# A change to a kernel

A Trainium2 kernel in Tile. Each change is traced through the code before it is run; then its result is given, and at the end why.

## The inputs

From the reference program:

~~~python
D_MODEL = 2048
BATCH = 1
SEQ = 512
DEPTH = 2
CHUNK = 64
N_MIXERS = 2
Q_BLOCK = 128
MLA_HEADS = 16
QK_NOPE = 128
QK_ROPE = 64
V_HEAD = 128
Q_LORA = 512
KV_LORA = 512
ROPE_THETA = 10000.0
MLA_QK = QK_NOPE + QK_ROPE
MLA_WIDTH = MLA_HEADS * V_HEAD
MLA_IN = Q_LORA + KV_LORA + QK_ROPE + MLA_WIDTH
ML_HEADS = 8
ML_QK = 128
ML_V = 256
ML_QK_WIDTH = ML_HEADS * ML_QK
ML_WIDTH = ML_HEADS * ML_V
CONV_W = 4
ML_IN = 2 * ML_QK_WIDTH + 2 * ML_WIDTH + 2 * ML_HEADS + ML_WIDTH
ALPHA = (2 * DEPTH) ** 0.25
BETA = (8 * DEPTH) ** -0.25
EPS = 1e-6
kernel_name = 'hybrid_mla_mlstm_deepnorm'
_drawn_inputs = setup_inputs
def setup_inputs(seed: int = 0) -> dict:
    key = jax.random.key(seed)
    ks = jax.random.split(key, 20)
    n_a = (DEPTH + N_MIXERS - 1) // N_MIXERS
    n_b = DEPTH // N_MIXERS
    def nrm(k, shape, scale):
        return jax.random.normal(k, shape, jnp.float32) * scale
    x = nrm(ks[0], (BATCH, SEQ, D_MODEL), 1.0)
    offsets = jax.random.randint(ks[1], (BATCH, 1), 0, 4096, dtype=jnp.int32)
    positions = offsets + jnp.arange(SEQ, dtype=jnp.int32)[None, :]
    mla_w_in = nrm(ks[2], (n_a, D_MODEL, MLA_IN), D_MODEL ** -0.5)
    mla_q_norm = 1.0 + nrm(ks[3], (n_a, Q_LORA), 0.02)
    mla_w_qb = nrm(ks[4], (n_a, Q_LORA, MLA_HEADS * MLA_QK), Q_LORA ** -0.5)
    mla_kv_norm = 1.0 + nrm(ks[5], (n_a, KV_LORA), 0.02)
    mla_w_kvb = nrm(ks[6], (n_a, KV_LORA, MLA_HEADS * (QK_NOPE + V_HEAD)), KV_LORA ** -0.5)
    mla_w_out = nrm(ks[7], (n_a, MLA_WIDTH, D_MODEL), BETA * MLA_WIDTH ** -0.5)
    ml_w_in = nrm(ks[8], (n_b, D_MODEL, ML_IN), D_MODEL ** -0.5)
    ml_conv_w = nrm(ks[9], (n_b, CONV_W, 2 * ML_QK_WIDTH), CONV_W ** -0.5)
    ml_conv_b = nrm(ks[10], (n_b, 2 * ML_QK_WIDTH), 0.02)
    i_bias = nrm(ks[11], (n_b, ML_HEADS), 0.1)
    f_bias = jnp.linspace(3.0, 6.0, ML_HEADS, dtype=jnp.float32)[None, :] + nrm(ks[12], (n_b, ML_HEADS), 0.1)
    ml_gate_b = jnp.concatenate([i_bias, f_bias], axis=-1)
    ml_head_norm = 1.0 + nrm(ks[13], (n_b, ML_WIDTH), 0.02)
    ml_w_out = nrm(ks[14], (n_b, ML_WIDTH, D_MODEL), BETA * ML_WIDTH ** -0.5)
    ln_w = 1.0 + nrm(ks[15], (DEPTH, D_MODEL), 0.02)
    ln_b = nrm(ks[16], (DEPTH, D_MODEL), 0.02)
    return {'x': x, 'positions': positions,
            'mla_w_in': mla_w_in, 'mla_q_norm': mla_q_norm, 'mla_w_qb': mla_w_qb,
            'mla_kv_norm': mla_kv_norm, 'mla_w_kvb': mla_w_kvb, 'mla_w_out': mla_w_out,
            'ml_w_in': ml_w_in, 'ml_conv_w': ml_conv_w, 'ml_conv_b': ml_conv_b,
            'ml_gate_b': ml_gate_b, 'ml_head_norm': ml_head_norm, 'ml_w_out': ml_w_out,
            'ln_w': ln_w, 'ln_b': ln_b}
def setup_inputs(seed=0):
    import zlib
    import numpy as np
    out = dict(_drawn_inputs(seed))
    spreads = {}
    factors = {'mla_q_norm': 8.0, 'mla_kv_norm': 8.0, 'ml_conv_b': 8.0, 'ml_head_norm': 8.0}
    for name, (base, spread) in spreads.items():
        noise = np.random.default_rng([zlib.crc32(name.encode()), seed]).standard_normal(out[name].shape)
        drawn = base * np.exp(spread * noise) if base else spread * noise
        out[name] = __import__('jax').numpy.asarray(drawn.astype(out[name].dtype))
    for name, factor in factors.items():
        out[name] = (out[name] * factor).astype(out[name].dtype)
    return out
~~~

## The kernel

This version passes the check below. Parts that the changes do not touch are left out, as marked.

~~~python
import math
from contextlib import ExitStack
import concourse.bass as bass
import concourse.tile as tile
from concourse import mybir
from concourse._compat import with_exitstack
from concourse.masks import make_identity
F32 = mybir.dt.float32
F32R = mybir.dt.float32r
I32 = mybir.dt.int32
AF = mybir.ActivationFunctionType
ALU = mybir.AluOpType
AX = mybir.AxisListType
P = 128
D_MODEL = 2048
SEQ = 512
KT = D_MODEL // P
NTB = SEQ // P
EPS = 1e-6
ALPHA = 4.0 ** 0.25
H0 = 16
NOPE = 128
ROPE = 64
LORA = 512
QK = NOPE + ROPE
Z0 = 2 * LORA + ROPE
H1 = 8
DK = 128
DV = 256
O_K = H1 * DK
O_V = 2 * H1 * DK
O_O = O_V + H1 * DV
O_G = O_O + H1 * DV
O_Z = O_G + 2 * H1
N_H, N_V, N_T, N_E, N_E2 = 52, 12, 16, 3, 3
N_RAW, N_HL = 3, 3
MAGIC = 12582912.0
TWO_PI = 2.0 * math.pi
# ... lines 39 to 48 left out
        self.gen, self.ready, self.done, self.free = gen, ready, False, False
class Ahead:
    def __init__(self, makers, ahead):
        self.makers, self.ahead, self.items = makers, ahead, []
    def __len__(self):
        return len(self.makers)
    def __getitem__(self, i):
        while len(self.items) < min(i + 1 + self.ahead, len(self.makers)):
            self.items.append(self.makers[len(self.items)]())
        return self.items[i]
class Kern:
    def __init__(self, ctx, tc):
        self.tc, self.nc = tc, tc.nc
        pool = lambda name, **kw: ctx.enter_context(tc.tile_pool(name=name, bufs=1, **kw))
        self.const = pool("const")
        self.wp = pool("wp")
        self.sb = pool("sb")
        self.psp = pool("psp", space=bass.MemoryType.PSUM)
        self.dram = pool("dram", space=bass.MemoryType.DRAM)
        self.n = 0
        self.clk = 0.0
# ... lines 70 to 75 stand in the diff
        return t
    def start(self, gen):
        t = Task(gen, self.clk)
        t.free = True
        self.active.append(t)
        self._run(t)
        return t
    def _run(self, t):
        try:
            t.ready = next(t.gen) + self.clk
        except StopIteration:
            t.done = True
            self.active.remove(t)
    def tick(self):
        while True:
            while self.queue and sum(not t.free for t in self.active) < self.width and self.queue[0].ready <= self.clk:
                self.active.append(self.queue.pop(0))
            due = [t for t in self.active if t.ready <= self.clk]
            if not due:
                return
            self._run(min(due, key=lambda t: t.ready))
    def finish(self, t):
        while not t.done:
            if t not in self.active and sum(not a.free for a in self.active) < self.width:
                self.active.append(self.queue.pop(0))
                continue
            self._run(t if t in self.active else self.active[0])
    def name(self, s):
        self.n += 1
        return f"{s}{self.n}"
    def h(self, dt=F32):
        return self.sb.tile([P, SEQ], dt, tag="h", bufs=N_H, name=self.name("h"))
    def v(self, dt=F32):
        return self.sb.tile([P, 516], dt, tag="v", bufs=N_V, name=self.name("v"))
    def t(self, dt=F32):
        return self.sb.tile([P, SEQ], dt, tag="t", bufs=N_T, name=self.name("t"))
    def e(self, dt=F32):
        return self.sb.tile([P, SEQ], dt, tag="e", bufs=N_E, name=self.name("e"))
    def e2(self):
        return self.sb.tile([P, 256], F32, tag="e2", bufs=N_E2, name=self.name("e2"))
    def acc(self):
        return self.psp.tile([P, SEQ], F32, tag="acc", bufs=4, name=self.name("acc"))
    def ps(self):
        return self.psp.tile([P, SEQ], F32, tag="ps", bufs=4, name=self.name("ps"))
    def small(self, w=1, bufs=8):
        return self.const.tile([P, w], F32, tag=f"s{w}", bufs=bufs, name=self.name("s"))
# ... lines 122 to 125 left out
    def split(self, src, hi, lo):
        a = self.nc.scalar.copy(hi, src)
        b = self.nc.vector.tensor_tensor(lo, src, hi.bitcast(F32), op=ALU.subtract)
        return a, b
    def weights(self, src):
        shape = list(src.shape)
        n = math.prod(shape[1:])
        raw = self.wp.tile([P, 1024], F32, tag="raw", bufs=N_RAW, name=self.name("raw"))
        hi = self.wp.tile([P, 1024], F32R, tag="whi", bufs=N_HL, name=self.name("whi"))
        lo = self.wp.tile([P, 1024], F32R, tag="wlo", bufs=N_HL, name=self.name("wlo"))
        if len(shape) == 3:
            view = lambda a: a[:, :n].rearrange("p (k c) -> p k c", k=shape[1])
            self.nc.sync.dma_start(view(raw), src)
        else:
            view = lambda a: a[:, :n].rearrange("p (k h c) -> p k h c", k=shape[1], h=shape[2])
# ... lines 141 to 147 left out
    def tp(self, out, in_, ident):
# ... lines 149 to 152 left out
    def mm3(self, out, a, b, start, stop):
        self.mm(out, a[0], b[0], start, False)
        self.mm(out, a[0], b[1], False, False)
        self.mm(out, a[1], b[0], False, stop)
    def gemm_b(self, w, row0, col0, x, ncol=2, kts=4):
        nk = len(x)
        out = [self.acc() for _ in range(ncol)]
        for k0 in range(0, nk, kts):
            src = w[row0 + k0 * P : row0 + (k0 + kts) * P, col0 : col0 + ncol * P]
            wh, wl = self.weights(src.rearrange("(k p) c -> p k c", p=P))
            for j in range(ncol):
                js = slice(j * P, (j + 1) * P)
                for k in range(kts):
                    kk = k0 + k
                    self.mm3(out[j], (wh[:, k, js], wl[:, k, js]), x[kk], kk == 0, kk == nk - 1)
                    if k % 2:
                        self.tick()
        return out
    def gemm_a(self, w, col0, x, toks, last=1):
        nk = len(x)
        out = {tb: self.acc() for tb in toks}
        units = []
        for k0 in range(0, nk, 2):
            src = w[k0 * P : (k0 + 2) * P, col0 : col0 + 512]
            src = src.rearrange("(k p) c -> p k c", p=P)
            if nk - 2 * last <= k0 < nk - 2 * N_HL:
                raw = self.wp.tile([P, 1024], F32, tag="raw", bufs=N_RAW, name=self.name("raw"))
                raw = raw.rearrange("p (k c) -> p k c", k=2)
                self.nc.sync.dma_start(raw, src)
                wk = [(self.h(F32R), self.h(F32R)) for _ in range(2)]
                for k in range(2):
                    self.split(raw[:, k], *wk[k])
            else:
                wh, wl = self.weights(src)
                wk = [(wh[:, k], wl[:, k]) for k in range(2)]
            units += [(k0 + k, x[k0 + k], wk[k]) for k in range(2)]
            if nk - 2 * last <= k0 < nk - 2:
                continue
            for i, tb in enumerate(toks):
                s = slice(tb * P, (tb + 1) * P)
                for kk, (xh, xl), wk in units:
                    self.mm3(out[tb], (xh[:, s], xl[:, s]), wk, kk == 0, kk == nk - 1)
                self.tick()
            units = []
        return out
    def rsqrt_small(self, a, w=1):
        nc = self.nc
        y = self.small(w)
        nc.gpsimd.tensor_tensor(y, a, self.mhalf[:, :w], op=ALU.pow)
        return self.newton(y, a, self.small(w), nc.vector)
    def newton(self, y, a, t, eng):
        eng.tensor_tensor(t, y, y, op=ALU.mult)
        eng.tensor_tensor(t, t, a, op=ALU.mult)
# ... lines 206 to 211 stand in the diff
        self.ident = c.tile([P, P], F32, name="ident")
        make_identity(nc, self.ident)
        self.ones = c.tile([P, P], F32, name="ones")
        nc.gpsimd.memset(self.ones, 1.0)
        self.mhalf = c.tile([P, 4], F32, name="mhalf")
        nc.gpsimd.memset(self.mhalf, -0.5)
        self.half_pi = c.tile([P, 1], F32, name="half_pi")
        nc.gpsimd.memset(self.half_pi, math.pi / 2)
        warm = c.tile([P, 1], F32, name="warm")
        nc.scalar.copy(warm, self.half_pi)
    def params(self, rope_c, q_norm, kv_norm, conv_w, conv_b, head_norm, gate_b, ln_w, ln_b):
# ... lines 223 to 226 left out
        rows = self.e()
        loads = [(conv_w[0].rearrange("j (c p) -> (j c) p", p=P), 64), (conv_b[0].rearrange("(c p) -> c p", p=P), 16),
                 (head_norm[0].rearrange("(c p) -> c p", p=P), 16), (ln_w[0].rearrange("(c p) -> c p", p=P), 16),
                 (ln_b[0].rearrange("(c p) -> c p", p=P), 16)]
        r0 = 0
        for src, n in loads:
# ... lines 233 to 236 left out
        tp = self.ps()
# ... lines 238 to 243 left out
        self.head_norm = lambda vt: par[:, 80 + vt : 81 + vt]
# ... lines 245 to 251 left out
    def rope_tables(self, positions):
        nc, V = self.nc, self.nc.vector
# ... lines 254 to 259 left out
        two = _pieces(TWO_PI, (12, 12))
# ... lines 261 to 274 left out
        nc.scalar.activation(sin, x, AF.Sin, scale=self.rope_c[:, 1:2])
        V.scalar_tensor_tensor(q, x, -1.0, x, op0=ALU.mult, op1=ALU.max)
        nc.scalar.activation(cos, q, AF.Sin, bias=self.half_pi[:, 0:1], scale=-1.0)
# ... lines 278 to 288 left out
    def load_x(self, x):
        nc = self.nc
        def get(kt):
# ... lines 292 to 294 left out
            tp = self.ps()
            for tb in range(NTB):
                self.tp(tp[:, tb * P : (tb + 1) * P], s3[:, tb], self.ident)
            hi, lo = self.h(F32R), self.h(F32R)
# ... lines 299 to 326 left out
    def mla(self, x, positions, w_in, w_qb, w_kvb, load_params):
# ... lines 328 to 330 left out
        def lora(col0, first):
            ps = [self.acc() for _ in range(4)]
            for k0 in range(0, KT, 2):
                wk = []
                for n in (1, 1) if first and k0 == 0 else (2,):
                    while first and len(xT) < min(k0 + len(wk) + (1 if k0 == 0 else 2), KT):
                        xT.append(get(len(xT)))
                    src = w_in[(k0 + len(wk)) * P : (k0 + len(wk) + n) * P, col0 : col0 + LORA]
# ... lines 339 to 358 left out
        raw = self.wp.tile([P, 1024], F32, tag="raw", bufs=N_RAW, name="kr_raw")
# ... lines 360 to 363 left out
        for half in range(2):
            wt = self.wp.tile([P, 1024], F32R, tag="whi", bufs=N_HL, name=f"kr_w{half}")
            w3 = wt.rearrange("p (k c) -> p k c", c=P)
            src = r3[:, half * 8 : half * 8 + 8]
# ... lines 368 to 372 left out
        kr = self.e()
        nc.scalar.copy(kr[0:ROPE], kr_ps[ROPE:P])
        nc.vector.tensor_tensor(kr[0:ROPE], kr_ps[0:ROPE], kr[0:ROPE], op=ALU.add)
        krh, krl = self.v(F32R)[:, :SEQ], self.v(F32R)[:, :SEQ]
# ... lines 377 to 392 left out
        for grp in range(H0 // 4):
# ... lines 394 to 406 left out
            for tb in range(NTB):
                hi, lo = self.h(F32R), self.h(F32R)
                self.split(v_ps[tb], hi, lo)
                vt.append((hi, lo))
            for pair in range(2):
                ps2 = slice(4 * grp + 2 * pair, 4 * grp + 2 * pair + 2)
                def project(view, c):
# ... lines 414 to 420 left out
                    res = []
                    for j in range(2):
                        hi, lo = self.h(F32R), self.h(F32R)
                        self.split(out[j], hi, lo)
                        res.append((hi, lo))
                    return res
                kt = project(kv[:, :, ps2, 0:NOPE], ckv)
                qt = project(qv[:, :, ps2, 0:NOPE], cq)
                wh, wl = self.weights(qv[:, :, ps2, NOPE:QK])
                wh, wl = (w.rearrange("p k h c -> p k (h c)") for w in (wh, wl))
                r_ps = self.acc()
                for k in range(4):
                    self.mm3(r_ps, (wh[:, k], wl[:, k]), cq[k], k == 0, k == 3)
                self.tick()
                qr = [self.h(F32R), self.h(F32R)]
                def q_stack(r, qr=qr):
                    for j in range(2):
                        a, b = slice(64 * j, 64 * j + 64), slice(64 - 64 * j, 128 - 64 * j)
                        nc.scalar.copy(qr[j][a], r[a])
                        nc.vector.tensor_tensor(qr[j][b], r[a], qr[j][a].bitcast(F32), op=ALU.subtract)
                rot = self.start(self.rope(r_ps, P, q_stack))
                for j in range(2):
# ... lines 443 to 451 stand in the diff
            yield 1.0
        yield 1.5
        big, mid, low = self.t(), self.t(), self.t()
        pt = [mid[:, 384:512], low[:, 0:256], mid[:, 0:384], big]
        for bi in range(NTB):
            n = (bi + 1) * P
            qs = slice(bi * P, (bi + 1) * P)
            s = self.ps()
            self.mm3(s[:, :n], (q[0][:, qs], q[1][:, qs]), (k[0][:, :n], k[1][:, :n]), True, False)
            self.mm(s[:, :n], qr[:, qs], kr[0][:, :n], False, False)
            self.mm(s[:, :n], qr[:, qs], kr[1][:, :n], False, True)
            nc.vector.memset(s[0:64, n - 64 : n], -3.0e38)
            m, b, tot, r = (self.small() for _ in range(4))
            nc.vector.tensor_reduce(m, s[:, :n], AX.X, ALU.max, negate=True)
            nc.vector.tensor_scalar(b, m, scale, None, ALU.mult)
            nc.scalar.activation(pt[bi], s[:, :n], AF.Exp, bias=b, scale=scale, accum_out=tot)
            nc.vector.reciprocal(r, tot)
            nc.vector.tensor_scalar(pt[bi], pt[bi], r, None, ALU.mult)
            yield 1.3 if bi < 3 else 5.0
        hi = [self.t(F32R) for _ in range(3)]
        lo = [self.t(F32R) for _ in range(3)]
        part = lambda a: [a[0], a[1][:, 0:384], a[2][:, 0:256], a[1][:, 384:512]]
        hi, lo = part(hi), part(lo)
        for kb in range(NTB):
            tp = self.ps()
            n = (NTB - kb) * P
            for bi in range(kb, NTB):
                self.tp(tp[:, (bi - kb) * P : (bi - kb + 1) * P], pt[bi][:, kb * P : (kb + 1) * P], self.ident)
                self.clk += 0.107
            self.split(tp[:, :n], hi[kb], lo[kb])
            yield 1.2 if kb < 3 else 3.0
# ... lines 483 to 511 stand in the diff
        raw = self.wp.tile([P, 1024], F32, tag="raw", bufs=N_RAW, name="g_raw")
        r3 = raw[:, : KT * 16].rearrange("p (k c) -> p k c", c=16)
        nc.sync.dma_start(r3, w_in[:, O_G:O_Z].rearrange("(k p) c -> p k c", p=P))
        ps = self.acc()
        for half in range(2):
            wt = self.wp.tile([P, 1024], F32R, tag="whi", bufs=N_HL, name=f"g_w{half}")
            nc.gpsimd.memset(wt.bitcast(F32), 0.0)
            w4 = wt.rearrange("p (k a b c) -> p k a b c", a=2, b=2, c=32)
            src = r3[:, half * 8 : half * 8 + 8].rearrange("p k (b c) -> p k b c", c=H1)
            self.split(src, w4[:, :, 0, :, 0:H1], w4[:, :, 1, :, 0:H1])
            w3 = wt.rearrange("p (k c) -> p k c", c=P)
            for k in range(8):
                kk = half * 8 + k
                self.mm(ps, w3[:, k], x[kk][0], kk == 0, False)
                self.mm(ps, w3[:, k], x[kk][1], False, kk == KT - 1)
        return self.gate_rows(ps)
    def gate_rows(self, ps):
        nc, V = self.nc, self.nc.vector
        tmp, gi, lf = self.e(), self.h(), self.h()
        nc.scalar.activation(tmp[0:8], ps[64:72], AF.Identity, bias=self.gate_b[64:72])
# ... lines 532 to 541 left out
        V.tensor_tensor(s, s, a, op=ALU.mult)
        V.tensor_tensor(a, s, s, op=ALU.mult)
# ... lines 544 to 546 left out
        V.scalar_tensor_tensor(s, lf8, 1.0, s, op0=ALU.add, op1=ALU.mult)
        V.tensor_scalar(f, f, 0.0, None, ALU.min)
        V.scalar_tensor_tensor(lf8, s, -2.0, f, op0=ALU.mult, op1=ALU.add)
# ... lines 550 to 552 left out
        V.tensor_tensor_scan(m8, lf8, gi8, 0.0, op0=ALU.add, op1=ALU.max)
        rows = self.h()
        nc.gpsimd.memset(rows[0:64], 0.0)
        nc.scalar.activation(rows[32:40], m8, AF.Exp, scale=-1.0)
        self.R = [self.dram.tile([H1, SEQ - sb * P], F32, name=f"decay{sb}") for sb in range(NTB)]
        for sb in range(NTB):
            n = SEQ - sb * P
            ts = slice(sb * P, SEQ)
            V.tensor_tensor_scan(cum[:, :n], one[:, :n], lf8[:, ts], 0.0, op0=ALU.mult, op1=ALU.add)
            V.tensor_tensor(rows[0:8, sb * P : (sb + 1) * P], gi8[:, sb * P : (sb + 1) * P], cum[:, 0:P], op=ALU.subtract)
            c = self.t()[0:8, :n]
            V.tensor_tensor(c, cum[:, :n], m8[:, ts], op=ALU.subtract)
            nc.gpsimd.dma_start(self.R[sb], c)
        yield 40.0
# ... lines 567 to 575 stand in the diff
        V.tensor_scalar(a, ps, self.conv_w(3, ct), self.conv_b(ct), ALU.mult, ALU.add)
        for d in range(1, 4):
            V.scalar_tensor_tensor(a[:, d:], ps[:, : SEQ - d], self.conv_w(3 - d, ct), a[:, d:], op0=ALU.mult, op1=ALU.add)
        nc.scalar.activation(y, a, AF.Sigmoid)
        nc.gpsimd.tensor_tensor(a, a, y, op=ALU.mult)
# ... lines 581 to 603 stand in the diff
    def decays(self, hd):
        d = self.part([self.t() for _ in range(3)])
# ... lines 606 to 619 stand in the diff
            ss = slice(sb * P, (sb + 1) * P)
            self.mm3(s[:, :n], (k[0][:, ss], k[1][:, ss]), (q[0][:, sb * P :], q[1][:, sb * P :]), True, True)
            V.scalar_tensor_tensor(d[sb], s[:, :n], DK ** -0.5, d[sb], op0=ALU.mult, op1=ALU.mult)
            self.split(d[sb], hi[sb], lo[sb])
            yield 1.5 if sb < 3 else 1.0
        c0 = (hd % 2) * 258
        hn = {}
        def values(tb):
            hp = self.ps()
            for sb in range(tb + 1):
                blk = slice((tb - sb) * P, (tb - sb + 1) * P)
                sh, sl = hi[sb][:, blk], lo[sb][:, blk]
                vh, vl = vs[sb]
                self.mm(hp[:, 0:258], sh, vh[:, c0 : c0 + 258], sb == 0, False)
                self.mm(hp[:, 0:258], sl, vh[:, c0 : c0 + 258], False, False)
                self.mm(hp[:, 0:256], sh, vl[:, c0 : c0 + 256], False, sb == tb)
# ... lines 636 to 649 stand in the diff
                self.tp(tp[:, j * P : (j + 1) * P], hn[tb][:, j * P : (j + 1) * P], self.ident)
# ... lines 651 to 658 stand in the diff
            if tb:
                turn(tb - 1)
        yield 3.0
# ... lines 662 to 701 stand in the diff
                        mla_w_kvb, mla_w_out, ml_w_in, ml_conv_w, ml_conv_b, ml_gate_b, ml_head_norm, ml_w_out,
                        ln_w, ln_b, rope_c, out):
    K = Kern(ctx, tc)
    nc = tc.nc
    K.constants()
    params = lambda: K.params(rope_c, mla_q_norm, mla_kv_norm, ml_conv_w, ml_conv_b, ml_head_norm, ml_gate_b, ln_w, ln_b)
    n1 = K.dram.tile([SEQ, D_MODEL], F32, name="n1")
    gscr = K.dram.tile([D_MODEL, SEQ], F32, name="gscr")
    rows = lambda a, tb, cb: a[tb * P : (tb + 1) * P, cb * 512 : (cb + 1) * 512]
    g = K.mla(x, positions, mla_w_in[0], mla_w_qb[0], mla_w_kvb[0], params)
    x1 = []
    def resid0(tb, cb, t):
        nc.scalar.dma_start(t, rows(x[0], tb, cb))
    turned = {(0, 1): 0, (2, 3): 0}
    class Turned:
        def __len__(self):
            return KT
        def __getitem__(self, kt):
# ... lines 720 to 725 stand in the diff
                t = r[tb, cb]
                nc.vector.tensor_scalar(t, t, moments[tb][0], moments[tb][1], ALU.subtract, ALU.mult)
                nc.gpsimd.dma_start(rows(n1, tb, cb), t)
        yield 7.0
        t0 = toks[0] * P
        for kt in range(KT):
            if toks[0] == 0:
                x1.append((K.h(F32R), K.h(F32R)))
            tp = K.ps()
            for i, tb in enumerate(toks):
                K.tp(tp[:, i * P : (i + 1) * P], r[tb, kt // 4][:, (kt % 4) * P : (kt % 4 + 1) * P], K.ident)
                K.clk += 0.107
            y = K.e2()
            if toks[0] and kt % 2:
                nc.scalar.activation(y, tp[:, :256], AF.Identity, bias=K.lnb0(kt), scale=K.lnw0(kt))
            else:
                nc.vector.tensor_scalar(y, tp[:, :256], K.lnw0(kt), K.lnb0(kt), ALU.mult, ALU.add)
            K.split(y, x1[kt][0][:, t0 : t0 + 256], x1[kt][1][:, t0 : t0 + 256])
            turned[toks] = kt + 1
# ... lines 745 to 784 stand in the diff
            for cb in range(4):
                if cb not in ln1:
                    ln1[cb] = bcast(ln_w[1:2], cb), bcast(ln_b[1:2], cb)
                w, b = ln1[cb]
                t = r[tb, cb]
                nc.vector.scalar_tensor_tensor(t, t, moments[tb][0], w, op0=ALU.subtract, op1=ALU.mult)
# ... lines 791 to 797 stand in the diff
def _rope_constants():
    import numpy as np
    p = np.arange(P)
    freq = 10000.0 ** (-2.0 * (p % 32) / ROPE)
    return np.stack([freq, np.where(p % 64 < 32, 1.0, -1.0)], axis=1).astype(np.float32)
def kernel(**inputs):
    import numpy as _np
    import concourse.bacc as _bacc
    from concourse.bass_utils import run_bass_kernel_spmd as _run
    nc = _bacc.Bacc("TRN2", target_bir_lowering=False, num_devices=1)
    arrays, args = {}, []
    given = [(name, _np.ascontiguousarray(inputs[name])) for name in _INS] + [("rope_c", _rope_constants())]
    for name, a in given:
        arrays[f"in_{name}_dram"] = a
        args.append(nc.dram_tensor(f"in_{name}_dram", a.shape, mybir.dt.from_np(a.dtype), kind="ExternalInput").ap())
    args.append(nc.dram_tensor("out_0_dram", (1, SEQ, D_MODEL), F32, kind="ExternalOutput").ap())
# ... lines 814 to 817 left out
~~~

## The check

Each version is built for the chip and then run in the instruction-level simulator with its race detector on. The run must end, and the outputs must be finite and agree with the reference within bounds. A version can fail by a data race, a semaphore race, a deadlock, NaN or inf, wrong values, a read of memory that it has not written, or a refusal by the build. The simulator fills memory that was never written with NaN and refuses most reads of bytes that still belong to an earlier tile. Tile gives a tile its slot at its first write; tiles of one tag take their slots in the order in which the code first writes them, while other ready work may be reordered; a deadlock over slots is found when the kernel is built.

## Change 1, to the kernel above

~~~diff
--- before.py
+++ after.py
@@ -70,6 +70,7 @@
         self.order = None
         self.width = 2
         self.queue, self.active = [], []
+        self.banks = self.acc, self.ps
     def add(self, gen, delay=0.0):
         t = Task(gen, self.clk + delay)
         self.queue.append(t)
@@ -206,6 +207,97 @@
         eng.tensor_scalar(t, t, -0.5, 1.5, ALU.mult, ALU.add)
         eng.tensor_tensor(y, y, t, op=ALU.mult)
         return y
+    def combos(self, te, to, alloc):
+        G = self.nc.gpsimd
+        a11, a21, a12, a22 = te[:, 0:256], te[:, 256:512], to[:, 0:256], to[:, 256:512]
+        G.tensor_tensor(a11, a21, a11, op=ALU.subtract)
+        G.tensor_tensor(a21, a21, a22, op=ALU.add)
+        G.tensor_tensor(a22, a22, a11, op=ALU.add)
+        G.tensor_tensor(a12, a12, a22, op=ALU.subtract)
+        out = []
+        for t in (te, to):
+            hi, lo = alloc(), alloc()
+            self.split(t, hi, lo)
+            out.append((hi, lo))
+        return out
+    def quad(self, w, c0, c1, x, S, third, done):
+        nc = self.nc
+        V, G = nc.vector, nc.gpsimd
+        first, second = self.banks
+        self.banks = second, first
+        two = lambda f: [f(), f()]
+        blk = lambda kt, c: w[kt * P : (kt + 1) * P, c : c + 512]
+        half = lambda a: (a[:, 0:512], a[:, 512:1024])
+        toks = lambda a, j: tuple(v[:, j * 256 : j * 256 + 256] for v in a)
+        def raw(*src):
+            t = self.wp.tile([P, 1024], F32, tag="raw", bufs=N_RAW, name=self.name("raw"))
+            for v, a in zip(half(t), src):
+                nc.sync.dma_start(v, a)
+            return t
+        def pair():
+            return (self.wp.tile([P, 1024], F32R, tag="whi", bufs=N_HL, name=self.name("whi")),
+                    self.wp.tile([P, 1024], F32R, tag="wlo", bufs=N_HL, name=self.name("wlo")))
+        def mul(ps, a, i, hl, j):
+            for b in range(2):
+                s = slice(b * P, (b + 1) * P)
+                self.mm3(ps[b], (a[0][:, s], a[1][:, s]), (half(hl[0])[j], half(hl[1])[j]), i == 0, i == KT // 2 - 1)
+            self.tick()
+        n = KT // 2
+        p1, p3 = two(first), two(first)
+        for i in range(n):
+            t = raw(blk(2 * i, c0), blk(2 * i + 1, c1))
+            hl = pair()
+            self.split(t, *hl)
+            mul(p1, toks(x[2 * i], 0), i, hl, 0)
+            mul(p3, toks(S[i][1], 0), i, hl, 1)
+        e1 = two(self.t)
+        for b in range(2):
+            nc.scalar.copy(e1[b], p1[b])
+        e3 = [third(b, p3[b]) for b in range(2)]
+        p5, p7 = two(second), two(second)
+        t2, p6 = [], None
+        for i in range(n):
+            t = raw(blk(2 * i, c0), blk(2 * i + 1, c1))
+            b12 = self.e()
+            nc.sync.dma_start(b12, blk(2 * i, c1))
+            b11, b22 = half(t)
+            t2.append(self.t())
+            G.tensor_tensor(b22, b12, b22, op=ALU.subtract)
+            G.tensor_tensor(t2[i], b11, b22, op=ALU.subtract)
+            V.tensor_tensor(b11, b12, b11, op=ALU.subtract)
+            hl = pair()
+            self.split(t, *hl)
+            mul(p5, toks(S[i][0], 1), i, hl, 0)
+            mul(p7, toks(S[i][0], 0), i, hl, 1)
+            if i % 2:
+                hl = pair()
+                for j in range(2):
+                    self.split(t2[i - 1 + j], half(hl[0])[j], half(hl[1])[j])
+                p6 = p6 or two(first)
+                for j in range(2):
+                    mul(p6, toks(S[i - 1 + j][1], 1), i - 1 + j, hl, j)
+        u2, u5 = two(self.t), two(self.t)
+        for b in range(2):
+            V.tensor_tensor(u2[b], p6[b], e1[b], op=ALU.add)
+        for b in range(2):
+            V.tensor_tensor(u5[b], p5[b], u2[b], op=ALU.add)
+            G.tensor_tensor(e3[b], e3[b], u5[b], op=ALU.add)
+            V.tensor_tensor(u2[b], p7[b], u2[b], op=ALU.add)
+        for b in range(2):
+            done(b, 1, e3[b], None)
+            done(2 + b, 1, u5[b], p7[b])
+        p2, p4 = two(first), two(first)
+        for i in range(n):
+            t = raw(blk(2 * i + 1, c0))
+            b21, t4 = half(t)
+            G.tensor_tensor(t4, b21, t2[i], op=ALU.subtract)
+            hl = pair()
+            self.split(t, *hl)
+            mul(p2, toks(x[2 * i + 1], 0), i, hl, 0)
+            mul(p4, toks(x[2 * i + 1], 1), i, hl, 1)
+        for b in range(2):
+            done(b, 0, e1[b], p2[b])
+            done(2 + b, 0, u2[b], p4[b])
     def constants(self):
         nc = self.nc
         c = self.const
@@ -443,9 +535,10 @@
                     hh = 2 * pair + j
                     vs = [(hi[:, hh * P : (hh + 1) * P], lo[:, hh * P : (hh + 1) * P]) for hi, lo in vt]
                     i = 4 * grp + hh
-                    g[i] = g[i], self.add(self.attend(qt[j], kt[j], qr[j], (krh, krl), vs, g[i], rot))
+                    g[i] = [g[i], None]
+                    g[i][1] = self.add(self.attend(qt[j], kt[j], qr[j], (krh, krl), vs, g[i], i < H0 - 2, rot))
         return g
-    def attend(self, q, k, qr, kr, vs, g, rot):
+    def attend(self, q, k, qr, kr, vs, g, there, rot):
         nc = self.nc
         scale = QK ** -0.5
         while not rot.done:
@@ -483,29 +576,55 @@
         o = self.ps()
         for kb in range(NTB):
             self.mm3(o[:, kb * P :], vs[kb], (hi[kb], lo[kb]), kb == 0, kb == NTB - 1)
-        nc.vector.tensor_tensor(g, o, g, op=ALU.mult)
-    def out_proj(self, w_out, g, resid, finish, last=1):
-        nc = self.nc
+        z = g[0]
+        if not there:
+            g[0] = self.e()
+        nc.vector.tensor_tensor(g[0], o, z, op=ALU.mult)
+    def out_proj(self, w_out, g, S, resid, finish, last=1):
+        nc = self.nc
+        V, G = nc.vector, nc.gpsimd
         r, tasks = {}, []
         stats = {tb: self.const.tile([P, 4, 6], F32, tag="bn", bufs=4, name=self.name("bn")) for tb in range(NTB)}
-        blocks = [((0, 1, 2, 3), 0), ((0, 1, 2, 3), 1)] + [(p, c) for p in ((0, 1), (2, 3)) for c in (2, 3)]
-        for toks, cb in blocks:
+        scr = self.dram.tile([SEQ, 512], F32, name=self.name("rscr"))
+        rows = lambda tb: scr[tb * P : (tb + 1) * P, :]
+        def plain(toks, cb, last=1):
             for tb in toks:
                 t = r[tb, cb] = self.t()
                 resid(tb, cb, t)
-            out = self.gemm_a(w_out, cb * 512, g, toks, last if toks[0] == 2 and cb == 3 else 1)
+            out = self.gemm_a(w_out, cb * 512, g, toks, last)
             for tb in toks:
                 t = r[tb, cb]
-                nc.vector.scalar_tensor_tensor(t, t, ALPHA, out[tb], op0=ALU.mult, op1=ALU.add)
-                nc.vector.bn_stats(stats[tb][:, cb], t)
-            if cb == 3:
-                moments = {}
-                for tb in toks:
-                    mv, a = self.small(2, 4), self.small()
-                    nc.vector.bn_aggr(mv, stats[tb])
-                    nc.vector.tensor_scalar(a, mv[:, 1:2], EPS, None, ALU.add)
-                    moments[tb] = mv[:, 0:1], self.rsqrt_small(a)
-                tasks.append(self.add(finish(toks, r, moments)))
+                V.scalar_tensor_tensor(t, t, ALPHA, out[tb], op0=ALU.mult, op1=ALU.add)
+                V.bn_stats(stats[tb][:, cb], t)
+        plain((0, 1, 2, 3), 0)
+        for tb in range(NTB):
+            nc.sync.dma_start(rows(tb), r[tb, 0])
+        def third(b, p3):
+            t = self.t()
+            resid(b, 2, t)
+            V.scalar_tensor_tensor(t, t, ALPHA, p3, op0=ALU.mult, op1=ALU.add)
+            return t
+        def done(tb, col, t, ps):
+            if ps is not None:
+                e = self.e()
+                resid(tb, 1 + col, e)
+                V.scalar_tensor_tensor(e, e, ALPHA, ps, op0=ALU.mult, op1=ALU.add)
+                G.tensor_tensor(t, t, e, op=ALU.add)
+            V.bn_stats(stats[tb][:, 1 + col], t)
+            r[tb, 1 + col] = t
+        self.quad(w_out, 512, 1024, g, S, third, done)
+        for toks in ((0, 1), (2, 3)):
+            for tb in toks:
+                r[tb, 0] = self.t()
+                nc.scalar.dma_start(r[tb, 0], rows(tb))
+            plain(toks, 3, last if toks[0] else 1)
+            moments = {}
+            for tb in toks:
+                mv, a = self.small(2, 4), self.small()
+                V.bn_aggr(mv, stats[tb])
+                V.tensor_scalar(a, mv[:, 1:2], EPS, None, ALU.add)
+                moments[tb] = mv[:, 0:1], self.rsqrt_small(a)
+            tasks.append(self.add(finish(toks, r, moments)))
         return tasks
     def gates(self, w_in, x):
         nc = self.nc
@@ -567,9 +686,8 @@
         tp = self.ps()
         for sb in range(NTB):
             self.tp(tp[:, sb * 64 : (sb + 1) * 64], rows[0:64, sb * P : (sb + 1) * P], self.ident[0:64, 0:64])
-        gt = self.h()
-        V.tensor_copy(gt[:, 0:256], tp[:, 0:256])
-        self.gt = gt[:, 0:256].rearrange("p (s c) -> p s c", c=64)
+        self.gt = self.ones[:, 0:64].rearrange("p (s a c) -> p s a c", s=NTB, c=H1)
+        V.tensor_copy(self.gt, tp[:, 0:256].rearrange("p (s a c) -> p s a c", s=NTB, c=32)[:, :, :, 0:H1])
     def conv_silu(self, ps, ct):
         nc, V = self.nc, self.nc.vector
         a, y = self.e(), self.e()
@@ -581,23 +699,6 @@
         hi, lo = self.h(F32R), self.h(F32R)
         self.split(a, hi, lo)
         return hi, lo
-    def gate_out(self, w_in, x, hd):
-        nc, V = self.nc, self.nc.vector
-        out = []
-        o_ps = self.gemm_b(w_in, 0, O_O + hd * DV, x)
-        eo = []
-        for ps in o_ps:
-            y = self.h()
-            nc.scalar.activation(y, ps, AF.Sigmoid)
-            eo.append(y)
-        z_ps = self.gemm_b(w_in, 0, O_Z + hd * DV, x)
-        for y, ps in zip(eo, z_ps):
-            t = self.e()
-            nc.scalar.activation(t, ps, AF.Sigmoid)
-            V.tensor_tensor(t, ps, t, op=ALU.mult)
-            nc.gpsimd.tensor_tensor(y, y, t, op=ALU.mult)
-            out.append(y)
-        return out
     @staticmethod
     def part(a):
         return [a[0], a[1][:, 0:384], a[2][:, 0:256], a[1][:, 384:512]]
@@ -606,14 +707,14 @@
         for sb in range(NTB):
             self.nc.gpsimd.dma_start(d[sb], self.R[sb][hd : hd + 1, :].broadcast_to([P, SEQ - sb * P]))
         return d
-    def cell(self, hd, d, q, k, vs, gate, gscr):
+    def cell(self, hd, d, q, k, vs, gate, out, gscr):
         nc, V = self.nc, self.nc.vector
         part = self.part
         hi = part([self.t(F32R) for _ in range(3)])
         lo = part([self.t(F32R) for _ in range(3)])
         for sb in range(NTB):
             n = SEQ - sb * P
-            nc.scalar.activation(d[sb], d[sb], AF.Exp, bias=self.gt[:, sb, hd : hd + 1])
+            nc.scalar.activation(d[sb], d[sb], AF.Exp, bias=self.gt[:, sb, 0, hd : hd + 1])
             nc.gpsimd.affine_select(out=d[sb][:, 0:P], in_=d[sb][:, 0:P], compare_op=ALU.is_ge, fill=0.0,
                                     base=0, pattern=[[1, P]], channel_multiplier=-1)
             s = self.ps()
@@ -636,14 +737,14 @@
             rd, ss, a = self.small(), self.small(), self.small()
             V.tensor_copy(a, hp[:, 256:257])
             V.scalar_tensor_tensor(a, a, -1.0, a, op0=ALU.mult, op1=ALU.max)
-            V.tensor_tensor(a, a, self.gt[:, tb, 32 + hd : 33 + hd], op=ALU.max)
+            V.tensor_tensor(a, a, self.gt[:, tb, 1, hd : hd + 1], op=ALU.max)
             V.reciprocal(rd, a)
             t = hn[tb] = self.e2()
             nc.scalar.activation(t, hp[:, 0:DV], AF.Square, scale=rd, accum_out=ss)
             V.tensor_scalar(ss, ss, 1.0 / DV, EPS, ALU.mult, ALU.add)
             y = self.rsqrt_small(ss)
             V.tensor_tensor(y, y, rd, op=ALU.mult)
-            V.tensor_scalar(t, hp[:, 0:DV], y, None, ALU.mult)
+            V.scalar_tensor_tensor(t, hp[:, 0:DV], y, gate(tb), op0=ALU.mult, op1=ALU.mult)
         def turn(tb):
             tp = self.ps()
             for j in range(2):
@@ -651,8 +752,7 @@
                 self.clk += 0.107
             ts = slice(tb * P, (tb + 1) * P)
             for j in range(2):
-                V.scalar_tensor_tensor(gate[j][:, ts], tp[:, j * P : (j + 1) * P], self.head_norm(2 * hd + j),
-                                       gate[j][:, ts], op0=ALU.mult, op1=ALU.mult)
+                nc.scalar.activation(out[j][:, ts], tp[:, j * P : (j + 1) * P], AF.Copy, scale=self.head_norm(2 * hd + j))
         for tb in range(NTB):
             values(tb)
             yield 2.5 if hd < H1 - 1 else 5.0
@@ -662,40 +762,96 @@
         turn(NTB - 1)
         if gscr is not None:
             for i in range(2):
-                nc.sync.dma_start(gscr[(2 * hd + i) * P : (2 * hd + i + 1) * P], gate[i])
-    def v_block(self, w_in, x, pair, toks):
-        out = self.gemm_a(w_in, O_V + pair * 512, x, toks)
-        res = {}
+                nc.sync.dma_start(gscr[(2 * hd + i) * P : (2 * hd + i + 1) * P], out[i])
+    def value_out(self, tb, c, t, vscr):
+        nc = self.nc
+        hi = self.e(F32R)
+        nc.scalar.copy(hi, t)
+        nc.vector.tensor_tensor(t, t, hi.bitcast(F32), op=ALU.subtract)
+        for v, src in zip(vscr, (hi.bitcast(F32), t)):
+            nc.sync.dma_start(v[tb * P : (tb + 1) * P, c : c + 512], src)
+    def values_out(self, w_in, x, c0, toks, vscr):
+        out = self.gemm_a(w_in, O_V + c0, x, toks)
         for tb in toks:
+            t = self.t()
+            self.nc.scalar.copy(t, out[tb])
+            self.value_out(tb, c0, t, vscr)
+    def v_block(self, vscr, pair):
+        res = []
+        for tb in range(NTB):
             hi, lo = self.v(F32R), self.v(F32R)
-            self.nc.gpsimd.memset(hi.bitcast(F32), 1.0)
-            view = lambda a: a.rearrange("p (h c) -> p h c", c=258)[:, :, 0:DV]
-            self.split(out[tb].rearrange("p (h c) -> p h c", c=DV), view(hi), view(lo))
-            res[tb] = (hi, lo)
+            h3 = hi.bitcast(F32).rearrange("p (h c) -> p h c", c=258)
+            self.nc.gpsimd.memset(h3[:, :, DV:258], 1.0)
+            for v, a in zip(vscr, (h3[:, :, 0:DV], lo.bitcast(F32).rearrange("p (h c) -> p h c", c=258)[:, :, 0:DV])):
+                src = v[tb * P : (tb + 1) * P, pair * 512 : pair * 512 + 512]
+                self.nc.sync.dma_start(a, src.rearrange("p (h c) -> p h c", c=DV))
+            res.append((hi, lo))
         return res
-    def mlstm(self, w_in, x, gscr, late):
+    def mlstm_combos(self, x, S):
+        G = self.nc.gpsimd
+        for i in range(KT // 2):
+            te, to = self.e(), self.e()
+            for t, (hi, lo) in ((te, x[2 * i]), (to, x[2 * i + 1])):
+                G.tensor_tensor(t, hi.bitcast(F32), lo.bitcast(F32), op=ALU.add)
+            alloc = (lambda: self.v(F32R)[:, :SEQ]) if i < 3 else (lambda: self.h(F32R))
+            S.append(self.combos(te, to, alloc))
+            yield 4.0
+    def mlstm(self, w_in, x, gscr, late, background):
+        nc = self.nc
+        vscr = [self.dram.tile([SEQ, H1 * DV], F32, name=f"vscr{i}") for i in range(2)]
+        ascr = self.dram.tile([SEQ, H1 * DV], F32, name="ascr")
+        at = lambda a, tb, c: a[tb * P : (tb + 1) * P, c : c + 512]
+        self.values_out(w_in, x, 0, (0, 1), vscr)
+        self.values_out(w_in, late, 0, (2, 3), vscr)
+        late.close()
+        S = []
+        combos = self.add(self.mlstm_combos(x, S))
+        rows = self.start(self.gates(w_in, x))
+        self.values_out(w_in, x, 1536, (0, 1, 2, 3), vscr)
+        self.finish(combos)
+        def copied(b, ps):
+            t = self.t()
+            nc.scalar.copy(t, ps)
+            return t
+        def value(tb, col, t, ps):
+            if ps is not None:
+                nc.vector.tensor_tensor(t, t, ps, op=ALU.add)
+            self.value_out(tb, 512 + 512 * col, t, vscr)
+        self.quad(w_in, O_V + 512, O_V + 1024, x, S, copied, value)
+        self.finish(rows)
+        for pair in range(H1 // 2):
+            z = {}
+            def gate(tb, col, t, ps):
+                if ps is not None:
+                    nc.vector.tensor_tensor(t, t, ps, op=ALU.add)
+                e = self.e()
+                nc.scalar.activation(e, t, AF.Sigmoid)
+                if col:
+                    nc.gpsimd.tensor_tensor(t, t, e, op=ALU.mult)
+                    z[tb] = t
+                else:
+                    nc.gpsimd.tensor_tensor(t, e, z[tb], op=ALU.mult)
+                    nc.sync.dma_start(at(ascr, tb, pair * 512), t)
+            self.quad(w_in, O_O + pair * 512, O_Z + pair * 512, x, S, copied, gate)
         tasks = []
+        self.start(background)
         for pair in range(H1 // 2):
-            if pair == 0:
-                vs = self.v_block(w_in, x, 0, (0, 1))
-                vs.update(self.v_block(w_in, late, 0, (2, 3)))
-                rows = self.add(self.gates(w_in, x))
-            else:
-                vs = self.v_block(w_in, x, pair, (0, 1, 2, 3))
-            gate = self.gate_out(w_in, x, 2 * pair)
+            vs = self.v_block(vscr, pair)
             q_ps = self.gemm_b(w_in, 0, pair * 256, x)
             q = [self.conv_silu(q_ps[j], 2 * pair + j) for j in range(2)]
             k_ps = self.gemm_b(w_in, 0, O_K + pair * 256, x)
             k = [self.conv_silu(k_ps[j], 8 + 2 * pair + j) for j in range(2)]
-            if pair == 0:
-                self.finish(rows)
             for j in range(2):
                 hd = 2 * pair + j
-                if j:
-                    gate = self.gate_out(w_in, x, hd)
-                cell = self.cell(hd, self.decays(hd), q[j], k[j], vs, gate, gscr if pair < 3 else None)
+                a = [self.t().rearrange("p (b c) -> p b c", c=DV) for _ in range(2)]
+                for i in range(2):
+                    src = ascr[2 * i * P : (2 * i + 2) * P, hd * DV : (hd + 1) * DV]
+                    nc.sync.dma_start(a[i], src.rearrange("(b p) c -> p b c", p=P))
+                out = [self.h() if hd < H1 - 1 else self.e() for _ in range(2)]
+                cell = self.cell(hd, self.decays(hd), q[j], k[j], vs, lambda tb, a=a: a[tb // 2][:, tb % 2], out,
+                                 gscr if pair < 3 else None)
                 t = self.add(cell, 0.0 if j else 4.0)
-                tasks.append((t, gate))
+                tasks.append((t, out))
         return tasks
 @with_exitstack
 def hybrid_trunk_kernel(ctx: ExitStack, tc: tile.TileContext, x, positions, mla_w_in, mla_q_norm, mla_w_qb, mla_kv_norm,
@@ -720,6 +876,8 @@
             while turned[2, 3] < min(kt + 3, KT):
                 K._run(second)
             return x1[kt]
+        def close(self):
+            K.finish(second)
     def finish0(toks, r, moments):
         for tb in toks:
             for cb in range(4):
@@ -745,40 +903,56 @@
             yield 0.4 if toks[0] else 0.6
     def g0(i):
         def f():
-            t, task = g[i]
-            K.finish(task)
+            K.finish(g[i][1])
+            t = g[i][0]
             hi, lo = K.h(F32R), K.h(F32R)
             K.split(t, hi, lo)
+            if i % 2:
+                S0.append(K.combos(g[i - 1][0], t, salloc(i // 2)))
             return hi, lo
         return f
-    first, second = K.out_proj(mla_w_out[0], Ahead([g0(i) for i in range(H0)], 2), resid0, finish0)
+    def salloc(i):
+        return (lambda: K.v(F32R)[:, :SEQ]) if i in (0, 1, 7) else (lambda: K.h(F32R))
+    S0 = []
+    first, second = K.out_proj(mla_w_out[0], Ahead([g0(i) for i in range(H0)], 2), S0, resid0, finish0)
     K.finish(first)
     K.width = 1
-    cells = K.mlstm(ml_w_in[0], x1, gscr, Turned())
     def bcast(src, cb):
         t = K.h()
         nc.scalar.dma_start(t, src[0:1, cb * 512 : (cb + 1) * 512].broadcast_to([P, 512]))
         return t
+    x1r = K.dram.tile([SEQ, D_MODEL], F32, name="x1r")
+    def residual():
+        for cb in range(4):
+            w, b = bcast(ln_w[0:1], cb), bcast(ln_b[0:1], cb)
+            for tb in range(NTB):
+                t = K.h()
+                nc.scalar.dma_start(t, rows(n1, tb, cb))
+                nc.gpsimd.tensor_tensor(t, t, w, op=ALU.mult)
+                nc.gpsimd.tensor_tensor(t, t, b, op=ALU.add)
+                nc.gpsimd.dma_start(rows(x1r, tb, cb), t)
+                yield 8.0
+    cells = K.mlstm(ml_w_in[0], x1, gscr, Turned(), residual())
+    S1 = []
     def g1(i):
         def f():
-            task, gate = cells[i // 2]
+            task, out = cells[i // 2]
             K.finish(task)
             hi, lo = K.h(F32R), K.h(F32R)
-            t = gate[i % 2]
+            t = out[i % 2]
             if i < 12:
-                t = K.wp.tile([P, 1024], F32, tag="raw", bufs=N_RAW, name=K.name("g_raw"))[:, :SEQ]
+                t = K.t()
                 nc.sync.dma_start(t, gscr[i * P : (i + 1) * P])
             K.split(t, hi, lo)
+            last[i % 2] = t
+            if i % 2:
+                alloc = (lambda: K.v(F32R)[:, :SEQ]) if i < 2 or i > 11 else (lambda: K.h(F32R))
+                S1.append(K.combos(last[0], last[1], alloc))
             return hi, lo
         return f
-    ln0 = {}
+    last = {}
     def resid1(tb, cb, t):
-        nc.scalar.dma_start(t, rows(n1, tb, cb))
-        if cb not in ln0:
-            ln0[cb] = bcast(ln_w[0:1], cb), bcast(ln_b[0:1], cb)
-        w, b = ln0[cb]
-        nc.gpsimd.tensor_tensor(t, t, w, op=ALU.mult)
-        nc.gpsimd.tensor_tensor(t, t, b, op=ALU.add)
+        nc.scalar.dma_start(t, rows(x1r, tb, cb))
     ln1 = {}
     def finish1(toks, r, moments):
         for tb in toks:
@@ -791,7 +965,7 @@
                 nc.vector.scalar_tensor_tensor(t, t, moments[tb][1], b, op0=ALU.mult, op1=ALU.add)
                 nc.sync.dma_start(rows(out[0], tb, cb), t)
                 yield 2.0
-    for t in K.out_proj(ml_w_out[0], Ahead([g1(i) for i in range(KT)], 2), resid1, finish1, 5):
+    for t in K.out_proj(ml_w_out[0], Ahead([g1(i) for i in range(KT)], 2), S1, resid1, finish1, 5):
         K.finish(t)
 _INS = ["x", "positions", "mla_w_in", "mla_q_norm", "mla_w_qb", "mla_kv_norm", "mla_w_kvb", "mla_w_out", "ml_w_in",
         "ml_conv_w", "ml_conv_b", "ml_gate_b", "ml_head_norm", "ml_w_out", "ln_w", "ln_b"]
~~~

### Trace

1. The hunks in order.
   - `self.banks = self.acc, self.ps`: a pair of PSUM tags, 4 banks each.
   - `combos` and `quad`: a seven-product block multiply. Tags touched: `raw`, `whi`, `wlo`, `t`, `e`, `acc`, `ps`, and `h` and `v` through `alloc`.
   - `attend`: `g` becomes a list, and the last two heads write to an `e` tile.
   - `out_proj`: plain column block 0, `quad` for blocks 1 and 2, plain block 3; DRAM `rscr`.
   - `gate_rows`: `self.gt` moves into `self.ones[:, 0:64]`.
   - `gate_out` is removed; `cell` takes `gate(tb)` and separate `out` tiles.
   - `mlstm`: DRAM `vscr` and `ascr`, combos task, quads, then per head two extra `t` tiles `a`.
   - Kernel body: `close`, `S0`, `S1`, `residual`, DRAM `x1r`; `g1` reloads through `K.t()`.

2. Algebra of `quad`. `combos` gives D = A21-A11, S1 = A21+A22, S2 = A22+D, S4 = A12-S2. The first pass forms A11·B11 and S4·B22. The second sets `b22` = B12-B22, `t2` = B11-B12+B22, `b11` = B12-B11, so p5 = S1·T1, p7 = D·(B12-B22) (both factors negated), p6 = S2·T2. The third has `t4` = B21-T2, so p4 carries the minus sign that C21 needs. C12 = e3+u5, C22 = u5+p7, C21 = u2+p4 and C11 = e1+p2 all match. Start and stop flags: i == 0 and i == 7, one group per bank. The values are right.

3. `gt`: 4·2·8 = 64 columns. The source view has s=4, a=2, c=32 with 0:8 taken, so a=0 holds rows 0:8 and a=1 rows 32:40, as `rows` was filled. The readers use `[:, sb, 0, hd]` and `[:, tb, 1, hd]`. The index change closes. Whether a left-out line reads `self.ones` after this cannot be seen.

4. `h` (52) and `v` (12) in layer 0. x takes 32 `h`; `salloc` puts i = 2..6 in `h`, 20 more, making 52. `v` gets i = 0, 1 (8 tiles) beside `krh`, `krl`, and i = 7 only after `K.finish(g[15][1])`, which ends the readers of `kr`. 12 of 12. Fits.

5. `t` in layer 0. Inside `quad`: e1 2, e3 2, t2 8, u2 and u5 4, total 16 of 16. The block-0 `r` tiles leave through `nc.sync.dma_start(rows(tb), r[tb, 0])`. After it, t2 is free and r grows to 8+4+4 = 16. Fits exactly.

6. Could the second `quad`, whose `first` is `ps`, block the gates' `tp = self.ps()`? S takes 20 `h` on top of x1's 32, so the last combos wait for `rows`, which waits for `tp`. If `tp` came after p1, p3 and p6 were opened, that would be a cycle. The gates yield 40.0; `values_out(..., 1536, (0,1,2,3))` writes 16·4·3 = 192 matmuls of 512 columns, about 41 at 0.213 each. The clock increment is in left-out lines, but at that rate the last tick resumes the gates before the quad. No cycle is shown here.

7. `v_block`: memset of columns 256:258 of each 258 group, DMA of 0:256 in hi and lo. `cell` reads `vh` over 258 columns and `vl` over 256. Every byte read is written. `vscr` columns: 0:512, 1536:2048, and 512 and 1024 from the quad. All 2048 are covered before the reload. An unrounded `t` goes into `lo`; its effect on values is tiny. The Trainium skill does not say whether a builder objects.

8. `ascr`: `gate` with col 1 runs first and stores `z[tb]`; col 0 multiplies and stores. `done(b, 1, ...)` precedes `done(b, 0, ...)`. Closed.

9. `t` in the cell loop. Each head writes, at code time, `a` (2 tiles by `nc.sync.dma_start(a[i], src...)`) and `decays` (3 tiles by `nc.gpsimd.dma_start(d[sb], ...)`). Its `hi` and `lo` (3+3) are first written when the cell runs. Pair 0: 5+5 = 10, then cell 0 adds 6: 16. Pair 1's `a` and `d` come after two `gemm_b` calls, whose ticks start cells 0 and 1, so both cells' `hi`/`lo` stand ahead in tag order. Waiting there resolves.

10. The last pair. After heads 6 and 7 are prepared there is no further `gemm_b`; `gate_out` used to stand between `self.add` of head 6 and the preparation of head 7, and its ticks are gone. `add` only queues: `t = self.add(cell, 0.0 if j else 4.0)`. `mlstm` returns, and `out_proj` calls `plain((0, 1, 2, 3), 0)`, which begins with `t = r[tb, cb] = self.t()` and `resid(tb, cb, t)`, a DMA into four tiles. No tick lies between. So the order in tag `t` is a6, d6, a7, d7 (10), r (4), then `g1` reloads, then hi6 and lo6.

11. Does the tag hold them? N_T = 16, and 14 slots are taken. The `g1` reloads are temporary: i = 0 and 1 fill the last two, and `combos` at i = 1 (4 `v` beside pair 3's 8) releases them. Cell 6, sb = 0: hi0 and lo0 make 16, and the split then frees the first d tile: 15. sb = 1: `hi[1]` takes the 16th; `lo[1]` needs a 17th.

12. Can one of the 16 be released first?
    - d6's second tile holds sb 1 and sb 3; its reader at sb = 1 is the split waiting for `lo[1]`. The third holds sb 2, later in the same cell.
    - a6 is read in `values`: a6[0] is finished only after `values(1)`, which reads `hi[1]`/`lo[1]` through sb = 0..1, blk slices.
    - hi0 and lo0 are read until `values(3)`.
    - a7 and d7 belong to cell 7, whose hi and lo stand behind cell 6's in the tag.
    - r needs `scalar_tensor_tensor(t, t, ALPHA, out[tb])` after the full accumulation, kk = 15, so x[15], so `K.finish` of cell 7, which follows cell 6.
    
    All wait on the slot for `lo[1]`. Reordering other ready work does not help, since r, a7 and d7 are first written earlier in the same tag.

13. Check against the earlier kernel: with cell 6 ended by `gate_out`'s ticks, d7 3, r 4, hi/lo 6 is 13. d6's 3 and the four `a` tiles of heads 6 and 7 bring it to 20, and early release of d recovers too little. This agrees with the constant and with the failure.

14. The rest, briefly. `residual` takes three `h` at a time, with 20 `h` free after S dies. `x1r` is written before `resid1` reads it only if the background task has run that far. 16 blocks at 8.0 give 128, against four pairs of about 41 or more, so it ends in time. Head 7's `out` uses two of three `e`. No earlier fault appears.

15. Weighing. The arithmetic, the index changes and layer 0's slots hold. The cycle in tag `t` at the start of the second `out_proj` follows from code order and slot counts, on every schedule. The forecast is that the build finds a deadlock over `t` slots between cell 6's `lo`, the residual tiles and cell 7's preloaded tiles.

Verdict before the run: it deadlocks (chance of passing: 14 in 100).

### Result

The version deadlocked.

~~~text
DeadlockException: Deadlock detected!
Tile whi2929_13498 (needed by I-13501, InstTensorCopy from kernel.py::128) is waiting for a slot of tag 'whi' of pool 'wp' (bufs=3); all of that tag's slots are held by whi2848_13174, whi2873_13270, whi2900_13373.
Tile raw3017_13863 (needed by I-13866, InstDMACopy from kernel.py::139) is waiting for a slot of tag 'raw' of pool 'wp' (bufs=3); all of that tag's slots are held by raw2928_13497, raw2950_13578, raw2965_13650.
Tile t2841_13165 (needed by I-13166, InstDMACopy from kernel.py::955) is waiting for a slot of tag 't' of pool 'sb' (bufs=16); all of that tag's slots are held by t2680_12476, t2685_12483, t2805_13071, t2808_13074, t2820_13130, t2821_13131, t2824_13136, t2825_13137, t2826_13138, t2827_13143, t2828_13144, t2831_13149, t2832_13150, t2833_13151, t2839_13161, t2840_13163.
If the tiles on a line above must be live at the same time, raise bufs= for their tag or give some of them another tag.
  line 988, in kernel: with tile.TileContext(nc) as tc:
~~~

## Trying a fix

The `t` line is decisive: t2841, filled at line 955 in `resid1`, is the third tile of `plain((0, 1, 2, 3), 0)`. Counting names back, t2839 and t2840 are the first two; t2820, t2821, t2824 to t2828 and t2831 to t2833 are the ten `a` and `decays` tiles of heads 6 and 7. The other four are older, likely head 5's, whose cell is unfinished. Steps 10 to 12 took head 5 as finished. Without `gate_out` and its ticks, the preloads and residual tiles precede the cells' remaining `hi` and `lo` in tag order, while the residual tiles need `x[15]`, hence every cell. The `whi` and `raw` lines follow. A repair must end earlier cells before each pair's preloads, and the last pair before `out_proj`; the two extra `a` tiles then stay.

~~~diff
--- before.py
+++ after.py
@@ -842,4 +842,6 @@
             k_ps = self.gemm_b(w_in, 0, O_K + pair * 256, x)
             k = [self.conv_silu(k_ps[j], 8 + 2 * pair + j) for j in range(2)]
+            for t, _ in tasks:
+                self.finish(t)
             for j in range(2):
                 hd = 2 * pair + j
@@ -853,4 +855,6 @@
                 t = self.add(cell, 0.0 if j else 4.0)
                 tasks.append((t, out))
+        for t, _ in tasks:
+            self.finish(t)
         return tasks
 @with_exitstack
~~~

Each pair now starts with no older cell pending, so ten preloaded tiles and one cell's six `hi` and `lo` make exactly 16; the next cell's six wait only for the previous cell. The residual tiles come after all of them. Finishing in queue order never forces the background task. The sum has no slack, and the second `out_proj` needs all 52 `h`, 12 `v` and 16 `t` slots, so a hidden slot or value fault remains possible. Chance of passing: 70 in 100.

The patched version passed the check.

The pass confirms that ending the cells in those two places removes the deadlock and that the values agree; the patched version was not run on a chip. That the four older tiles are head 5's stays a reading from names. The patch cures the fault with more order than needed, giving up overlap with the last projection. "A repair must end earlier cells" is too strong: loading `a` and `decays` inside `cell` would also keep them from being written while earlier cells are unfinished. Neither hunk ran alone.

## Why change 1 failed

The deciding rule is the slot order of a tag: a tile written ahead for a queued task holds its slot while that task's later tiles stand behind whatever the code writes next. It comes from the message and from the check's rule on first writes. Before the change `gate_out` put ticks ahead of head 7's preload, so that cell 6 ended before it, and there were no `a` tiles to load, so head 7's preload, residual tiles and one cell's `hi` and `lo` came to 3 + 4 + 6 = 13.

On a chip. The build stops while the instructions are being ordered, so no program exists and nothing reaches a chip.

The trace in hindsight. Steps 10 to 12 decided it: the preloaded tiles of heads 6 and 7 plus the residual tiles leave `t` too few slots for the unfinished cells. The mechanism holds, but the stuck point was misplaced.

Step 11: "14 slots are taken" counts only heads 6 and 7 and four residual tiles. The message shows four older tiles beside the ten preloaded ones, and the third residual tile waits.

Step 11: "`lo[1]` needs a 17th" is false as the first block, since no `hi` or `lo` of cell 6 had a slot. For the same reason the `g1` reloads never filled "the last two", step 12's "All wait on the slot for `lo[1]`" is false, and step 15 wrongly puts cell 6's `lo` at the stuck point.

Step 10 left out that an earlier cell could still be unfinished.

The pass of the patched version settles the doubts in steps 3, 6 and 7: the new place of `gt`, the gates beside the second `quad` and the unrounded values in `lo` cause no failure in the check. Steps 3 and 6 rested partly on left-out lines.

To carry over. When a change writes a queued task's tiles before the task runs, list the tiles of that tag in first-write order, including those of tasks still unfinished. At each new tile, compare with `bufs` the number of earlier tiles whose release depends on that tile or on a later one of the tag.
